# A change to a kernel

A Trainium2 kernel in raw Bass. Each change is traced through the code before it is run; then its result is given, and at the end why.

## The inputs

From the reference program:

~~~python
D_MODEL = 2048
BATCH = 1
SEQ = 256
DEPTH = 1
PLE_DIM = 256
ATTN_HEADS = 16
ATTN_KV_HEADS = 4
ATTN_HEAD_DIM = 64
ATTN_GROUP = ATTN_HEADS // ATTN_KV_HEADS
ATTN_Q_WIDTH = ATTN_HEADS * ATTN_HEAD_DIM
ATTN_KV_WIDTH = ATTN_KV_HEADS * ATTN_HEAD_DIM
WINDOW = 128
ATTN_BLOCK = 128
ROPE_THETA = 10000.0
HGRN_WIDTH = D_MODEL // 2
HGRN_EXPAND = 128
HGRN_HEADS = HGRN_WIDTH // HGRN_EXPAND
HGRN_DK = HGRN_EXPAND
HGRN_DV = HGRN_WIDTH // HGRN_HEADS
HGRN_CHUNK = 64
D_FF = ((8 * D_MODEL + 3 * 256 - 1) // (3 * 256)) * 256
RMS_EPS = 1e-6
IN_SIZES = (ATTN_Q_WIDTH, ATTN_KV_WIDTH, ATTN_KV_WIDTH,
            HGRN_HEADS * HGRN_DK, HGRN_HEADS * HGRN_DK, HGRN_HEADS * HGRN_DV, HGRN_HEADS * HGRN_DV,
            D_MODEL, D_MODEL)
IN_WIDTH = sum(IN_SIZES)
DEPTH_2 = 2
D_FOURIER = D_MODEL // 2
FOURIER_GROUPS = 8
FOURIER_GROUP_DIM = D_FOURIER // FOURIER_GROUPS
V_HEAD_DIM = 128
D_ATTN = D_MODEL // 2
N_HEADS = D_ATTN // V_HEAD_DIM
QK_NOPE_DIM = 128
def setup_inputs(seed=0):
    out = dict(first_inputs(seed))
    for name, value in second_inputs(seed + 1).items():
        if name != "x":
            out[name + "_2"] = value
    return out
def setup_inputs(seed=0):
    import zlib
    import numpy as np
    out = dict(_drawn_inputs(seed))
    spreads = {}
    factors = {'attn_sinks': 3.077,
     'hgrn_gnorm': 3.795,
     'g_mix_post': 3.887,
     'g_ffn_pre': 3.934,
     'g_ffn_post': 5.387,
     'g_ple_pre': 8.0,
     'g_ple_post': 5.672,
     'b_ada_2': 8.0,
     'q_norm_2': 8.0,
     'w_q_b_2': 4.884,
     'kv_norm_2': 8.0}
    for name, (base, spread) in spreads.items():
        noise = np.random.default_rng([zlib.crc32(name.encode()), seed]).standard_normal(out[name].shape)
        drawn = base * np.exp(spread * noise) if base else spread * noise
        out[name] = __import__('jax').numpy.asarray(drawn.astype(out[name].dtype))
    for name, factor in factors.items():
        out[name] = (out[name] * factor).astype(out[name].dtype)
    return out
~~~

## The kernel

This version passes the check below. Parts that the changes do not touch are left out, as marked.

~~~python
from contextlib import ExitStack
from collections import deque
import numpy as np
import concourse.bass as bass
from concourse import mybir
F32 = mybir.dt.float32
F32R = mybir.dt.float32r
I32 = mybir.dt.int32
ALU = mybir.AluOpType
ACTF = mybir.ActivationFunctionType
AX = mybir.AxisListType
P = 128
D = 2048
DFF = 5632
NRAW = 4
NSPL = 4
LEAD = 3
SLACK = 4.5
EPS = 1e-6
MAGIC = 12582912.0
ALPHA = 4.0 ** 0.25
TWO_PI = 2.0 * np.pi
# ... lines 23 to 26 left out
LEVELS = (64, 32, 16, 8, 4, 2, 1)
K_ID, K_U, K_ONE, K_AM, K_HM = 0, 128, 256, 384, 640
K_IF = K_HM + 64 * len(LEVELS)
K_MH = K_IF + 32
K_N = K_MH + 4
# ... lines 32 to 94 left out
FPARTS = ((0, 4), (4, 8), (8, 11))
# ... lines 96 to 110 left out
def program(nc, A, out):
    es = ExitStack()
    with es:
        def sb(name, shape, dt=F32):
            return es.enter_context(nc.sbuf_tensor(name, shape, dt))
        def sem(name):
            return es.enter_context(nc.semaphore(name))
        CST = sb("cst", [P, K_N])
        COLS = sb("cols", [P, 80])
        BCOL = sb("bcol", [P, 96])
        MOD = sb("mod", [P, 96])
        ROPE = sb("rope", [P, 2, 2, 2, 32])
        ST = sb("st", [P, 256])
        RAW = sb("raw", [P, NRAW, 1024])
        WH = sb("wh", [P, NSPL, 1024], F32R)
        WL = sb("wl", [P, NSPL, 1024], F32R)
        HH = sb("hh", [P, 16, 256], F32R)
        HL = sb("hl", [P, 16, 256], F32R)
        AH = sb("ah", [P, 16, 256], F32R)
        AL = sb("al", [P, 16, 256], F32R)
        AR = sb("arena", [P, 88 * 256])
        BANK = [es.enter_context(nc.psum_tensor(f"bank{i}", [P, 512], F32)) for i in range(8)]
        queue = {n: [] for n in ("pe", "act", "dve", "pool", "sp")}
        esem = {n: sem(f"s_{n}") for n in ("pe", "act", "dve", "pool")}
        count = dict.fromkeys(esem, 0)
        dsem = {}
        def flatten(ws):
            o = []
            for w in ws:
                if isinstance(w, list):
                    o += flatten(w)
                elif w is not None:
                    o.append(w)
            return o
        clock = dict.fromkeys(("pe", "act", "dve", "pool", "sp", "dma"), 0.0)
        at_ = {}
        def size(ap):
            n = 1
            for d in ap.shape[1:]:
                n *= d
            return n
        def put(eng, f, waits, sig=True, cost=0.1):
            flat = flatten(waits)
            end = max([clock[eng]] + [at_[w] + 0.1 for w in flat if w in at_]) + cost
            clock[eng] = end
            tok = None
            if sig:
                count[eng] += 1
                tok = (esem[eng], count[eng])
                at_[tok] = end + 0.15
            queue[eng].append((f, flat, esem[eng] if sig else None, 1))
            return tok
        def dma(eng, dst, src, s, waits):
            flat = flatten(waits)
            if s not in dsem:
                dsem[s] = [sem(f"d_{s}"), 0]
            dsem[s][1] += 16
            queue[eng].append((lambda e: e.dma_start(dst, src), flat, dsem[s][0], 16))
            clock["dma"] = max([clock["dma"]] + [at_[w] for w in flat if w in at_]) + size(dst) * 4 * dst.shape[0] / 360e3
            tok = (dsem[s][0], dsem[s][1])
            at_[tok] = clock["dma"] + 2.0
            return tok
        def now():
            return [(esem[n], count[n]) for n in esem if count[n]]
        def vcost(eng, ap):
            return 0.1 + size(ap) * (0.0025 if eng == "pool" else 0.00105)
        def mm(o, l, r, start, stop_, *w, sig=False, skip=False):
            return put("pe", lambda e: e.matmul(o, l, r, start=start, stop=stop_, skip_group_check=skip), w, sig,
                       size(r) / 2400.0 * (4 if r.dtype == F32 else 1) + 0.003)
        IDN = CST[:, K_ID:K_ID + P]
        ONES = CST[:, K_ONE:K_ONE + P]
        def tr(o, i, *w, sig=False, idn=None):
            idn = IDN if idn is None else idn
            return put("pe", lambda e: e.transpose(o, i, idn), w, sig, 0.12)
        def act(o, i, f, *w, scale=1.0, bias=None, accum=None):
            def g(e):
                k = {}
                if bias is not None:
                    k["bias"] = bias
                if accum is not None:
                    k["accum_out"] = accum
                return e.activation(o, i, f, scale=scale, **k)
            return put("act", g, w, cost=0.2 + size(o) / 1250.0)
        def tt(o, a, b, op, *w, eng="dve"):
            return put(eng, lambda e: e.tensor_tensor(o, a, b, op), w, cost=vcost(eng, o))
        def ts(o, a, s1, s2, op0, op1, *w, eng="dve"):
            if op1 is None:
                return put(eng, lambda e: e.tensor_scalar(o, a, s1, None, op0), w, cost=vcost(eng, o))
            return put(eng, lambda e: e.tensor_scalar(o, a, s1, s2, op0, op1), w, cost=vcost(eng, o))
        def stt(o, a, s, b, op0, op1, *w):
            return put("dve", lambda e: e.scalar_tensor_tensor(out=o, in0=a, scalar=s, in1=b, op0=op0, op1=op1), w,
                       cost=vcost("dve", o))
        def cp(o, i, *w, eng="dve"):
            if eng == "act":
                return act(o, i, ACTF.Copy, *w)
            return put(eng, lambda e: e.tensor_copy(o, i), w, cost=vcost(eng, o))
        def red(o, i, op, *w, negate=False):
            return put("dve", lambda e: e.tensor_reduce(o, i, AX.X, op, negate=negate), w, cost=vcost("dve", i))
        def kb(off, size):
            return AR[:, off * 256:(off + size) * 256]
        st_at = [0]
        def stat(n):
            o = st_at[0]
            if o + n > 256:
                o = 0
            st_at[0] = o + n
            return ST[:, o:o + n]
        def finish():
            blk = es.enter_context(nc.Block())
            def run(eng, name):
                seen = {}
                for f, waits, s, inc in queue[name]:
                    need = {}
                    for sm, v in waits:
                        need[id(sm)] = (sm, max(v, need.get(id(sm), (sm, 0))[1]))
                    for k, (sm, v) in need.items():
                        if seen.get(k, 0) < v:
                            eng.wait_ge(sm, v)
                            seen[k] = v
# ... lines 230 to 233 left out
            def _(e):
                run(e, "sp")
                if "out" in dsem:
                    e.wait_ge(dsem["out"][0], dsem["out"][1])
            @blk.gpsimd
            def _(e):
                run(e, "pool")
            @blk.scalar
            def _(e):
                run(e, "act")
            @blk.vector
            def _(e):
                run(e, "dve")
            @blk.tensor
            def _(e):
                run(e, "pe")
        acc_free = [[], []]
        free = deque([4, 5, 6, 7])
        bank_rel = {n: [] for n in range(4, 8)}
        def give(n, tok):
            bank_rel[n] = [tok]
            free.append(n)
        chain = deque()
        sides = []
        quick = deque()
        def step(g):
            try:
                next(g)
                return True
            except StopIteration:
                return False
        force = [False]
        def ready(*toks):
            while not force[0] and any(at_.get(t, 0) > clock["pe"] for t in flatten(toks)):
                yield
        def banks(n, *toks):
            yield from ready(*toks)
            while len(free) < n:
                yield
            return [free.popleft() for _ in range(n)]
        def emitted():
            return sum(len(q) for q in queue.values())
        def step_all(cond=None):
            for _ in range(8):
                n = emitted()
                while quick and not step(quick[0]):
                    quick.popleft()
                if cond is not None and cond():
                    return
                for g in ([chain[0]] if chain else []) + list(sides):
                    if not force[0] and max(clock["dve"], clock["act"]) > clock["pe"] + SLACK:
                        return
                    if not step(g):
# ... lines 287 to 294 left out
        def until(cond):
            n = 0
            while not cond():
                force[0] = n > 0
                step_all(cond)
                n += 1
                assert n < 5000, "stuck"
            force[0] = False
        def idle():
            until(lambda: not chain and not sides)
        CS = kb(48, 4)[:, 0:2 * 258].rearrange("p (k n) -> p k n", k=2)
        CC = kb(52, 1)
        WF = kb(53, 4).rearrange("p (g n) -> p g n", g=8)
        AB = kb(80, 8).rearrange("p (s g n) -> p s g n", s=2, g=8)
        def prefetch(l, rel):
# ... lines 310 to 314 left out
            def mixes():
                for s in range(2):
                    for g in (0, 4):
                        (bk,) = yield from banks(1, t_c)
                        t = mm(BANK[bk][:, :], CC[:, s * P:(s + 1) * P], WF[:, g:g + 4, :].rearrange("p g n -> p (g n)"),
                               True, True, t_c, bank_rel[bk], sig=True)
                        yield
                        t = cp(AB[:, s, g:g + 4, :].rearrange("p g n -> p (g n)"), BANK[bk][:, :], t, rel, eng="act")
                        give(bk, t)
                tk["ab"] = t
# ... lines 325 to 327 left out
            def __init__(self, hi, lo):
                self.hi, self.lo = hi, lo
                self.tok = [None] * 16
                self.read = [None] * 16
        H, Y = Split(HH, HL), Split(AH, AL)
# ... lines 333 to 335 left out
        STG = kb(2, 1)[0:16, 0:128]
        t_stg = dma("sp", STG, A["g_mix_pre"].rearrange("a (r c) -> (a r) c", c=P), "stg", [])
        t_x = [dma("sp", X0[:, :, 0:512], xd[:, :, 0:512], "x0", [])]
        STK, STB = kb(0, 1)[:, 0:128], kb(0, 1)[:, 128:256]
# ... lines 340 to 347 left out
        NSTK = at
        t_stk = dma("pool", STB[0:96, :], A["b_ada_2"].rearrange("a (r c) -> (a r) c", c=P), "stk", [])
        POSI, POSF = kb(1, 1)[0:4, 0:128].bitcast(I32), kb(1, 1)[0:4, 128:256]
# ... lines 351 to 356 left out
        POS = ST[:, 248:252]
        LBR = kb(32, 8).rearrange("p (a n) -> p a n", a=2)
        SINK = ST[:, 232:248]
        GN = ST[:, 96:224]
        st_lim = 96
        def stat(n):
            o = st_at[0]
            if o + n > st_lim:
                o = 0
            st_at[0] = o + n
            return ST[:, o:o + n]
        WORK = {}
# ... lines 369 to 375 left out
        stream = stream_of(blocks)
        where = [n for n, it in enumerate(stream) if it[0] == "g"]
        ptr = [0]
        raw_rel = []
        split_tok = []
        unit_tok = []
        ADA = [kb(80, 4), kb(84, 4)]
        ada_rel = [None, None]
        ada_prev = [None]
        ada_n = [0]
        mod_tok = {}
        t_ccol = [None]
        def ada_reduce(l, c, buf, tok):
            o = MOD[:, 48 * l + 8 * c:48 * l + 8 * c + 8]
            for h in range(2):
                (bk,) = yield from banks(1, tok)
                for j in range(4):
                    t = tr(BANK[bk][:, j * P:(j + 1) * P], ADA[buf][:, (4 * h + j) * P:(4 * h + j + 1) * P],
                           tok if j == 0 else None, bank_rel[bk] if j == 0 else None, sig=(j == 3))
                if h:
                    ada_rel[buf] = t
                yield
                t = red(o[:, 4 * h:4 * h + 4], BANK[bk][:, :].rearrange("p (j n) -> p j n", j=4), ALU.add, t)
                give(bk, t)
            t = tt(o, o, BCOL[:, 48 * l + 8 * c:48 * l + 8 * c + 8], ALU.add, t)
            if c in (2, 3):
                t = ts(o, o, 1.0, None, ALU.add, None, t)
            mod_tok[l, c] = t
        def take_item():
            i = ptr[0]
            ptr[0] += 1
# ... lines 407 to 423 left out
            else:
# ... lines 425 to 430 left out
                if k == 0:
                    assert ada_n[0] < 32 or ada_rel[buf] is not None
                    tl = ts(ADA[buf], raw, cc, None, ALU.mult, None, t, t_ccol[0], ada_rel[buf])
                    ada_rel[buf] = None
# ... lines 435 to 443 left out
        CCOL = COLS[:, 48:64]
        def block(name, operand, kts, evac, *args, early=None):
# ... lines 446 to 454 left out
            for u in range(0, nk, 2):
                kk = min(2, nk - u)
                g = gu[0]
                lim = where[min(g + LEAD, len(where) - 1)]
                while ptr[0] <= lim:
                    take_item()
                for q in range(kk):
# ... lines 462 to 477 left out
                    operand.read[kts[u + q]] = t
                gu[0] += 1
                step_all()
            def done(tok):
                acc_free[a] = [tok]
            if early is not None:
                quick.append(early(acc, t, done, *args))
            (sides if name == "pproj" else chain).append(evac(acc, t, done, *args))
        def tr_split(nat, toks, dst, kts, scale=None, bias=None, tmp=None, tmp_rel=None, res=None):
            if not isinstance(toks, list):
                toks = [toks]
            parts = []
            for k0 in range(0, len(kts), 2):
                kk = kts[k0:k0 + 2]
                if not parts:
                    (bk,) = yield from banks(1, toks)
                elif free:
                    (bk,) = yield from banks(1)
                else:
                    for z in parts:
                        put_split(*z)
                    parts = []
                    (bk,) = yield from banks(1)
                b = BANK[bk]
                for q in range(len(kk)):
                    for m in range(2):
                        f = q == 0 and m == 0
                        t = tr(b[:, q * 256 + m * P:q * 256 + (m + 1) * P],
                               nat[:, m, (k0 + q) * P:(k0 + q + 1) * P],
                               toks if f else None, bank_rel[bk] if f else None,
                               sig=(q == len(kk) - 1 and m == 1))
                if res is not None:
                    res["pe"] = t
                parts.append((bk, t, dst, kk, k0, scale, bias, tmp, tmp_rel))
            yield
# ... lines 513 to 515 left out
        def put_split(bk, t, dst, kk, k0, scale, bias, tmp, tmp_rel):
# ... lines 517 to 521 left out
            if bias is not None:
                T = tmp[(k0 // 2) % 2]
                r = tmp_rel.get((k0 // 2) % 2)
                for q in range(n):
                    o = T[:, q * 256:(q + 1) * 256]
# ... lines 527 to 531 left out
                T = T.rearrange("p (k t) -> p k t", k=2)[:, 0:n, :]
# ... lines 533 to 548 left out
        BNS = ST[:, 96:144].rearrange("p (m c s) -> p m c s", m=2, c=4)
        def bn_stats(m, c, src, *w):
            return put("dve", lambda e: e.bn_stats(BNS[:, m, c, :], src[:, m, c * 512:(c + 1) * 512]), w,
                       cost=0.6)
        def rstd_of(ss, n, *w):
            m = ss.shape[1]
            s, r = stat(m), stat(m)
            t = red(s, ss, ALU.add, *w)
            t = ts(s, s, 1.0 / n, EPS, ALU.mult, ALU.add, t)
            t = tt(r, s, CST[:, K_MH:K_MH + m], ALU.pow, t, eng="pool")
            return r, t
        JUNK = kb(58, 2)
        junk = {"a": None}
        def square_sum(src, accum, *w):
            n = src.shape[-1]
            o = JUNK[:, 0:n]
            junk["a"] = act(o, src, ACTF.Square, *w, junk["a"], accum=accum)
            return junk["a"]
        t_id = t_cst
        def cols_gen():
            tp = cp(POSF, POSI, t_pos)
            yield from next_unit()
            bk = free.popleft()
            tr(BANK[bk][:, 0:NSTK], STK[0:NSTK, :], t_stk, t_id, bank_rel[bk], idn=CST[0:NSTK, K_ID:K_ID + NSTK])
            tr(BANK[bk][:, 128:224], STB[0:96, :], idn=CST[0:96, K_ID:K_ID + 96])
            t = tr(BANK[bk][:, 256:260], POSF, tp, idn=CST[0:4, K_ID:K_ID + 4], sig=True)
            t1 = cp(COLS[:, 0:NSTK], BANK[bk][:, 0:NSTK], t)
            cp(BCOL[:, :], BANK[bk][:, 128:224], t)
# ... lines 577 to 580 left out
        def cols_of(name, l=0):
            o = col[name, l]
            return [COLS[:, o + i:o + i + 1] for i in range(min(16, NSTK - o))]
        GM = ST[:, 0:16]
        bk = free.popleft()
# ... lines 586 to 589 left out
        x_rd = []
        force[0] = True
        def x_part(c, res):
            yield from tr_split(X0[:, :, c * 512:(c + 1) * 512], [t_x[c], t_gm], H, list(range(4 * c, 4 * c + 4)),
                                scale=[GM[:, 4 * c + i:4 * c + i + 1] for i in range(4)], res=res)
        def x_load(c):
            cs = slice(c * 512, (c + 1) * 512)
            t_x.append(dma("sp", X0[:, :, cs], xd[:, :, cs], f"x{c}", []))
        for _ in x_part(0, {}):
            pass
        force[0] = False
        take_item()
        take_item()
# ... lines 603 to 611 left out
        def x_rest():
            for c in (1, 2, 3):
                res = {}
                yield from x_part(c, res)
            x_rd.append(res["pe"])
        chain.append(x_rest())
        SS = ST[:, 224:232].rearrange("p (m c) -> p m c", m=2)
# ... lines 619 to 624 left out
        def next_unit():
            g = gu[0]
            while gu[0] == g and not force[0]:
                yield
        def x_stats():
            for m in range(2):
                for c in range(4):
                    t = square_sum(X0[:, m, c * 512:(c + 1) * 512], SS[:, m, c:c + 1], t_x[c])
                    if c % 2:
                        yield from next_unit()
            x_rd.append(t)
            r, t = rstd_of(SS, D, t, t_cst2)
            t = cp(R1, r, t, t_gm)
            first["r1"] = t
            first["nr1"] = ts(NR1, R1, -1.0, None, ALU.mult, None, t)
        def tables():
# ... lines 641 to 643 left out
            RW = kb(40, 2)
# ... lines 645 to 668 left out
        chain.append(tables())
        def rope(nat, heads, ta, tb, outv, s, toks, rel):
            t_o = None
            for m in range(2):
# ... lines 673 to 686 left out
        AQT = kb(56, 8).rearrange("p (b s t) -> p b s t", b=2, s=4)
        AKT = kb(64, 2).rearrange("p (b t) -> p b t", b=2)
        AV = kb(66, 2).rearrange("p (m n) -> p m n", m=2)
        TA = kb(40, 4).rearrange("p (m n) -> p m n", m=2)
        TB = kb(44, 4).rearrange("p (m n) -> p m n", m=2)
        TC = kb(68, 4).rearrange("p (m n) -> p m n", m=2)
# ... lines 693 to 698 left out
            def outv(m):
                def f(a, bb):
                    o = TA[:, m, :].rearrange("p (g k z n) -> p k g z n", g=4, k=2, z=2)
                    a5 = a.rearrange("p (k g) z n -> p k g z n", k=2)
                    b5 = bb.rearrange("p (k g) z n -> p k g z n", k=2)
                    return [(o[:, :, :, z, :], a5[:, :, :, z, :], b5[:, :, :, z, :], op)
                            for z, op in ((0, ALU.subtract), (1, ALU.add))]
                return f
# ... lines 707 to 729 left out
            def outv(m):
                def f(a, bb):
                    o = TA[:, m, 0:256].rearrange("p (h z n) -> p h z n", z=2, n=32)
                    return [(o[:, :, z, :], a[:, :, z, :], bb[:, :, z, :], op)
                            for z, op in ((0, ALU.subtract), (1, ALU.add))]
                return f
# ... lines 736 to 754 left out
        ON = kb(48, 8).rearrange("p (m n) -> p m n", m=2)
        on_tok = {}
        def attention(half):
            S = kb(72 + 8 * half, 4).rearrange("p (h k) -> p h k", h=4)
            PT = kb(76 + 8 * half, 4)
# ... lines 760 to 843 left out
        QT = kb(0, 8).rearrange("p (h t) -> p h t", h=8)
        KT = kb(8, 8).rearrange("p (h t) -> p h t", h=8)
        BT = kb(16, 8).rearrange("p (h t) -> p h t", h=8)
        V = kb(24, 8).rearrange("p (m n) -> p m n", m=2)
        HG = kb(32, 8).rearrange("p (m n) -> p m n", m=2)
# ... lines 849 to 863 left out
        chain.append(lb_gen())
        def tpose(src, toks, dsts, rd, eng, scale=None, rel=None):
            for s0 in (0, 2):
                (bk,) = yield from banks(1, toks)
# ... lines 868 to 918 left out
        def ev_hq(acc, tok, done, b):
            for m in range(2):
                t = act(TA[:, m, :], acc[m][:, :], ACTF.Silu, tok, first["r1"], first["rope"], tfree["A"], scale=R1[:, m:m + 1])
            done(t)
            yield
            rd = {}
            yield from tpose(TA, t, QT[:, 4 * b:4 * b + 4, :], rd, "act", scale=float(128 ** -0.5), rel=stk_read)
            tfree["A"] = [rd["pe"]]
            hg_tok["q", b] = rd["tok"]
        def ev_to(acc, tok, done, dst, func, rr, key, rel):
            for m in range(2):
                t = act(dst(m), acc[m][:, :], func, tok, rel(), scale=rr[:, m:m + 1])
            done(t)
            hg_tok[key] = t
            yield
# ... lines 934 to 945 left out
        def hgrn(b):
            E = kb(64 + 4 * b, 4)
            S = kb(72 + 4 * b, 4).rearrange("p (h m t) -> p h m t", h=4, m=2)
            X = kb(80 + 2 * b, 2).rearrange("p (h t) -> p h t", h=4)
# ... lines 950 to 956 left out
                def cut(z):
                    w = z.rearrange("p h t -> p (h t)").rearrange("p (n z l) -> p n z l", z=2, l=L)
                    return w[:, :, 0, :], w[:, :, 1, :]
# ... lines 960 to 1029 left out
            O = E.rearrange("p (m n) -> p m n", m=2)
# ... lines 1031 to 1042 left out
            SQ = S.rearrange("p h m t -> p (h m t)")
# ... lines 1044 to 1060 left out
        GA = kb(40, 16).rearrange("p (m n) -> p m n", m=2)
        gb_place = [kb(56, 4), kb(60, 4), kb(0, 4), kb(4, 4)]
        GB = [z.rearrange("p (m n) -> p m n", m=2) for z in gb_place]
# ... lines 1064 to 1074 left out
        XR = kb(64, 16).rearrange("p (m n) -> p m n", m=2)
        ph3 = now()
        t_x2 = [dma("pool", XR[:, m, :], xd[:, m, :], f"xr{m}", [ph3]) for m in range(2)]
        def ev_a(acc, tok, done, n):
            for m in range(2):
                o = GA[:, m, n * 512:(n + 1) * 512]
                t = tt(o, acc[m][:, :], o, ALU.mult, tok, hg_tok["ga", n])
            done(t)
            hg_tok["ma", n] = t
            yield
# ... lines 1085 to 1102 left out
        YR = kb(16, 16).rearrange("p (m n) -> p m n", m=2)
        GR = kb(32, 8)
        row_rel = [ph3]
        y_tok = {}
        def ev_post(acc, tok, done, n, t_row):
            rel = now() if n == 0 else None
            for m in range(2):
                t1 = square_sum(acc[m][:, :], SS[:, m, n:n + 1], tok, rel)
                t = tt(YR[:, m, n * 512:(n + 1) * 512], acc[m][:, :], GR[:, n * 512:(n + 1) * 512], ALU.mult,
                       tok, t1, t_row, rel)
            done(t)
            y_tok[n] = [t, t1]
            yield
# ... lines 1116 to 1154 left out
        def row_load(name, l, place, key, rel):
            return dma("pool", place, A[name][l:l + 1, :].partition_broadcast(P).rearrange("p a n -> p (a n)"),
                       key, [rel])
        def clear(op):
            for k in range(16):
                op.tok[k] = None
# ... lines 1161 to 1167 left out
        G_ = [kb(0, 4).rearrange("p (m n) -> p m n", m=2), kb(4, 4).rearrange("p (m n) -> p m n", m=2)]
        U_ = [kb(8, 4).rearrange("p (m n) -> p m n", m=2), kb(12, 4).rearrange("p (m n) -> p m n", m=2)]
        E_ = kb(40, 16).rearrange("p (m n) -> p m n", m=2)
# ... lines 1171 to 1173 left out
        def ev_gate(acc, tok, done, c):
            for m in range(2):
                t = act(G_[c % 2][:, m, :], acc[m][:, :], ACTF.Silu, tok, g_free[c % 2], frel,
                        scale=R1[:, m:m + 1])
            gk[c] = t
            done(t)
            yield
        def ev_up(acc, tok, done, c, kt0):
            for m in range(2):
                t = stt(U_[c % 2][:, m, :], acc[m][:, :], R1[:, m:m + 1], G_[c % 2][:, m, :], ALU.mult,
                        ALU.mult, tok, gk[c], u_free[c % 2], frel)
            done(t)
            g_free[c % 2] = [t]
            yield
            res = {}
            yield from tr_split(U_[c % 2], t, H, list(range(kt0, kt0 + 4)), res=res)
            u_free[c % 2] = [res["pe"]]
# ... lines 1191 to 1215 left out
        for part, (p0, p1) in enumerate(FPARTS):
# ... lines 1217 to 1221 left out
            if part == 2:
                PN = kb(56, 2).rearrange("p (m n) -> p m n", m=2)
# ... lines 1224 to 1234 left out
        def ev_p(acc, tok, done, n):
            for m in range(2):
                t = cp(E_[:, m, n * 512:(n + 1) * 512], acc[m][:, :], tok, eng="act")
            e_tok[n] = t
            done(t)
            yield
# ... lines 1241 to 1245 left out
        def ev_pg(acc, tok, done, n):
            G = G_[n % 2]
# ... lines 1248 to 1268 left out
        def layer(l, bn_tok, tk):
            x_tok = now()
            t_c = tk["c"]
            MV = ST[:, 144:148].rearrange("p (m s) -> p m s", m=2)
            LR, NM, VE = ST[:, 148:150], ST[:, 150:152], ST[:, 152:154]
            def ln_of(t):
                for m in range(2):
                    t = put("dve", lambda e, m=m: e.bn_aggr(MV[:, m, :], BNS[:, m, :, :].rearrange("p c s -> p (c s)")), [t])
                t = ts(VE, MV[:, :, 1], EPS, None, ALU.add, None, t)
                t = tt(LR, VE, CST[:, K_MH:K_MH + 2], ALU.pow, t, eng="pool")
                return stt(NM, MV[:, :, 0], -1.0, LR, ALU.mult, ALU.mult, t)
# ... lines 1280 to 1283 left out
            TX = [kb(0, 4).rearrange("p (m n) -> p m n", m=2), kb(4, 4).rearrange("p (m n) -> p m n", m=2)]
            TT2 = [kb(8, 2), kb(10, 2)]
            tmp_rel = {}
            def pre():
# ... lines 1288 to 1290 left out
                def norm(n):
                    cs = slice(n * 512, (n + 1) * 512)
                    tn[n] = [act(TX[n % 2][:, 0, :], XR[:, 0, cs], ACTF.Identity, t, rd[n % 2],
                                 scale=LR[:, 0:1], bias=NM[:, 0:1]),
                             ts(TX[n % 2][:, 1, :], XR[:, 1, cs], LR[:, 1:2], NM[:, 1:2], ALU.mult, ALU.add,
                                t, rd[n % 2], eng="pool")]
                norm(0)
                for n in range(4):
# ... lines 1299 to 1301 left out
                    yield from tr_split(TX[n % 2], tn[n] + t_mod + x_tok, H, list(range(4 * n, 4 * n + 4)),
                                        scale=sc1[4 * n:4 * n + 4], bias=sh[4 * n:4 * n + 4], tmp=TT2,
                                        tmp_rel=tmp_rel, res=res)
                    rd[n % 2] = [res["pe"]]
            clear(H)
            clear(Y)
            chain.append(pre())
            FY = kb(12, 8).rearrange("p (m n) -> p m n", m=2)
            CU = [kb(37, 2), kb(39, 2)]
            def ev_u(acc, tok, done, n):
                for m in range(2):
                    t = cp(FY[:, m, n * 512:(n + 1) * 512], acc[m][:, :], tok, x_tok, eng="act")
                tk["u", n] = t
                done(t)
                yield
            def fourier():
                cu_rel = [x_tok, x_tok]
                while ("u", 1) not in tk or "ab" not in tk:
                    yield
                for g2 in range(4):
                    for g in (2 * g2, 2 * g2 + 1):
                        (bk,) = yield from banks(1, tk["u", 0], tk["u", 1])
                        for k in range(2):
                            t = mm(BANK[bk][:, 0:258], FY[:, k, g * P:(g + 1) * P], CS[:, k, :], k == 0, k == 1,
# ... lines 1326 to 1334 left out
                        yield
                    (bk,) = yield from banks(1, tc)
                    for g in (2 * g2, 2 * g2 + 1):
                        for m in range(2):
# ... lines 1339 to 1349 left out
            QN = kb(29, 8).rearrange("p (h t) -> p h t", h=8)
            QR = kb(20, 4).rearrange("p (h t) -> p h t", h=4)
            KR = [kb(24, 1), kb(11, 1)]
            VN = kb(54, 8).rearrange("p (m n) -> p m n", m=2)
            ZT = kb(80, 4).rearrange("p (m n) -> p m n", m=2)
            TQ = kb(0, 4).rearrange("p (m n) -> p m n", m=2)
            TR_ = kb(4, 4).rearrange("p (m n) -> p m n", m=2)
            TS = kb(8, 4).rearrange("p (m n) -> p m n", m=2)
            KN = kb(45, 8).rearrange("p (h t) -> p h t", h=8)
            fr = {"q": None, "r": None}
            SQ2 = ST[:, 156:158].unsqueeze(2)
            RQ, RK = ST[:, 160:162], ST[:, 162:164]
            VQ = ST[:, 164:166]
            def rms2(ss, n, out_, t):
                t = ts(VQ, ss, 1.0 / n, EPS, ALU.mult, ALU.add, t)
                return tt(out_, VQ, CST[:, K_MH:K_MH + 2], ALU.pow, t, eng="pool")
            def ev_cq(acc, tok, done):
                pr = now()
                for m in range(2):
                    act(TQ[:, m, :], acc[m][:, :], ACTF.Copy, tok, pr)
                    t = square_sum(acc[m][:, :], SQ2[:, m, :], tok)
                done(t)
                yield
                tk["rq"] = rms2(ST[:, 156:158], 512, RQ, t)
                res = {}
                yield from tr_split(TQ, t, Y, [8, 9, 10, 11], scale=cols_of("q_norm_2", l), res=res)
                fr["q"] = [res["pe"], tk["rq"]]
            def ev_ckv(acc, tok, done):
                for m in range(2):
# ... lines 1379 to 1384 left out
                def outv(m):
                    def f(a, bb):
                        o = TS[:, m, 128:256].rearrange("p (d z n) -> p d z n", d=2, z=2)
                        return [(o[:, d, z, :], a[:, 0, z, :], bb[:, 0, z, :], op) for d in range(2)
                                for z, op in ((0, ALU.subtract), (1, ALU.add))]
                    return f
                yield from rope(TR_[:, :, 256:320], 1, TS[:, :, 0:64], TS[:, :, 64:128], outv, 1, [t], x_pre[0])
                t_o = rope.tok
                (bk,) = yield from banks(1, t_o)
                for m in range(2):
                    t = tr(BANK[bk][:, m * P:(m + 1) * P], TS[:, m, 128:256], t_o, bank_rel[bk], sig=(m == 1))
                yield
                t0 = put("dve", lambda e: e.memset(KR[0][64:P, :], 0.0), [x_tok])
                t1 = put("dve", lambda e: e.memset(KR[1][0:64, :], 0.0), [x_pre[0]])
                cp(KR[0][0:64, :], BANK[bk][0:64, 0:256], t, x_tok, eng="act")
                t2 = cp(KR[1][64:P, :], BANK[bk][64:P, 0:256], t, x_pre[0], eng="act")
                give(bk, t2)
                tk["kr"] = [t0, t1, t2]
                fr["q"] = [t, t2]
            TQ2 = [kb(0, 3).rearrange("p (m n) -> p m n", m=2), kb(3, 3).rearrange("p (m n) -> p m n", m=2)]
            TK = kb(6, 2).rearrange("p (m n) -> p m n", m=2)
            TP = kb(86, 2).rearrange("p (m n) -> p m n", m=2)
            tq_rel, tk_rel, tp_rel = [None, None], [None], [None]
            def out_qb(acc, tok, done, j):
                while "kr" not in tk:
                    yield
                for m in range(2):
                    t = act(TQ2[j % 2][:, m, :], acc[m][:, 0:384], ACTF.Copy, tok, tk["rq"], fr["q"], tk["kr"],
                            tq_rel[j % 2], scale=RQ[:, m:m + 1])
                done(t)
                tk["tq", j] = t
            def ev_qb(acc, tok, done, j):
                while ("tq", j) not in tk or "fy_now" not in tk:
                    yield
                t = tk["tq", j]
                v = TQ2[j % 2].rearrange("p m (h n) -> p m h n", h=2)
                (bk,) = yield from banks(1, t)
                for h in range(2):
                    for m in range(2):
                        tp = tr(BANK[bk][:, h * 256 + m * P:h * 256 + (m + 1) * P], v[:, m, h, 0:P], t, bank_rel[bk],
                                sig=(h == 1 and m == 1))
                for m in range(2):
                    a = TP[:, m, 0:128].rearrange("p (h z n) -> p h z n", h=2, z=2)
                    b = TP[:, m, 128:256].rearrange("p (h z n) -> p h z n", h=2, z=2)
                    src = v[:, m, :, 128:192].rearrange("p h (z n) -> p h z n", z=2)
                    sn = ROPE[:, 1, 0, m, :].unsqueeze(1).to_broadcast([P, 2, 32])
                    cs = ROPE[:, 1, 1, m, :].unsqueeze(1).to_broadcast([P, 2, 32])
                    for z in range(2):
                        tt(a[:, :, z, :], src[:, :, z, :], cs, ALU.mult, t, tp_rel[0], tk["fy_now"])
                        t3 = tt(b[:, :, z, :], src[:, :, 1 - z, :], sn, ALU.mult)
                    for z, op in ((0, ALU.subtract), (1, ALU.add)):
                        t_o = tt(a[:, :, z, :], a[:, :, z, :], b[:, :, z, :], op, t3)
                tq_rel[j % 2] = [tp, t_o]
                yield
                t2 = cp(QN[:, 2 * j:2 * j + 2, :].rearrange("p h t -> p (h t)"), BANK[bk][:, :], tp, x_tok, eng="act")
                give(bk, t2)
                (bk,) = yield from banks(1, t_o)
                for m in range(2):
                    tp = tr(BANK[bk][:, m * P:(m + 1) * P], TP[:, m, 0:128], t_o, bank_rel[bk], sig=(m == 1))
                tp_rel[0] = [tp]
                yield
                t2 = cp(QR[:, j, :], BANK[bk][:, 0:256], tp, x_tok, eng="act")
                give(bk, t2)
                tk["qn", j] = t2
            def out_kvb(acc, tok, done, j):
                while "kr" not in tk or "fy_now" not in tk:
                    yield
                for m in range(2):
                    v = acc[m][:, :].rearrange("p (h s n) -> p h s n", h=2, s=2)
                    act(TK[:, m, :].rearrange("p (h n) -> p h n", h=2), v[:, :, 0, :], ACTF.Copy, tok, tk["rk"],
                        fr["q"], tk["kr"], tk_rel[0], scale=RK[:, m:m + 1])
                    t = act(VN[:, m, 256 * j:256 * (j + 1)].rearrange("p (h n) -> p h n", h=2), v[:, :, 1, :],
                            ACTF.Copy, tk["fy_now"], junk["a"], scale=RK[:, m:m + 1])
                done(t)
                tk["v", j] = t
            def ev_kvb(acc, tok, done, j):
                while ("v", j) not in tk:
                    yield
                t = tk["v", j]
                (bk,) = yield from banks(1, t)
                for h in range(2):
                    for m in range(2):
                        tp = tr(BANK[bk][:, h * 256 + m * P:h * 256 + (m + 1) * P], TK[:, m, h * P:(h + 1) * P], t,
                                bank_rel[bk], sig=(h == 1 and m == 1))
                tk_rel[0] = [tp]
                yield
                t2 = cp(KN[:, 2 * j:2 * j + 2, :].rearrange("p h t -> p (h t)"), BANK[bk][:, :], tp, tk["fy_now"],
                        eng="act")
                give(bk, t2)
                tk["kn", j] = t2
            YA = kb(37, 8).rearrange("p (m n) -> p m n", m=2)
            SCL = float(192 ** -0.5)
            def mla(half):
                PB = kb(25 + 2 * half, 2).rearrange("p (h k) -> p h k", h=2)
                PT = kb(62, 2) if half else kb(84, 2)
                rel, prel_ = tk["fy_now"] + x_tok, tk["fy_now"] + x_tok
                for j in range(4):
                    while ("kn", j) not in tk:
                        yield
                    n = half
                    (bk,) = yield from banks(1, tk["qn", j], tk["kn", j])
                    t = None
                    for i in range(2):
                        h = 2 * j + i
                        o = BANK[bk][:, i * 256:(i + 1) * 256]
                        mm(o, QN[:, h, n * P:(n + 1) * P], KN[:, h, :], True, False,
                           [tk["qn", j], tk["kn", j], tk["kr"]], bank_rel[bk])
                        t = mm(o, QR[:, j, n * P:(n + 1) * P], KR[i], False, True, t, sig=True)
                    yield
# ... lines 1494 to 1503 left out
                    t_s = put("dve", lambda e, rs=rs, sm=sm: e.reciprocal(rs, sm), [t2])
                    (bk,) = yield from banks(1, t2)
                    for i in range(2):
                        for k in range(2):
                            tp = tr(BANK[bk][:, (2 * i + k) * P:(2 * i + k + 1) * P], PB[:, i, k * P:(k + 1) * P],
                                    t2, bank_rel[bk], sig=(i == 1 and k == 1))
                    rel = [tp]
                    yield
                    t = cp(PT, BANK[bk][:, :], tp, prel_)
                    give(bk, t)
                    yield
                    (bk,) = yield from banks(1, t)
                    for i in range(2):
                        h = 2 * j + i
                        for k in range(2):
                            tp = mm(BANK[bk][:, i * P:(i + 1) * P], PT[:, (2 * i + k) * P:(2 * i + k + 1) * P],
                                    VN[:, k, h * P:(h + 1) * P], k == 0, k == 1, [t, tk["v", j]], bank_rel[bk],
                                    sig=(i == 1 and k == 1))
                    prel_ = [tp]
                    yield
                    t = tt(YA[:, n, j * 256:(j + 1) * 256].rearrange("p (h n) -> p h n", h=2),
                           BANK[bk][:, 0:256].rearrange("p (h n) -> p h n", h=2),
                           rs.unsqueeze(2).to_broadcast([P, 2, P]), ALU.mult, tp, t_s, tk["fy_now"])
                    give(bk, t)
                    tk["ya", n, j] = t
                    yield
            s2 = [0]
            def stat2(n):
                o = s2[0]
                s2[0] = (o + n) % 24
                return ST[:, 166 + o:166 + o + n]
# ... lines 1535 to 1539 left out
            def note():
                while "fy" not in tk:
                    yield
                tk["fy_now"] = now()
            sides.append(note())
            zrel = [None]
            def ev_zf(acc, tok, done, n):
                while "fy_now" not in tk:
                    yield
                if n == 0:
                    zrel[0] = tk["fy_now"]
                for m in range(2):
                    t = act(ZT[:, m, :], acc[m][:, :], ACTF.Silu, tok, zrel[0])
# ... lines 1553 to 1559 left out
            def ev_za(acc, tok, done, n):
# ... lines 1561 to 1563 left out
                yield
                while any(("ya", m, j) not in tk for m in range(2) for j in (2 * n, 2 * n + 1)):
                    yield
                cs = slice(n * 512, (n + 1) * 512)
# ... lines 1568 to 1572 left out
            for z in range(2):
# ... lines 1574 to 1577 left out
                if z == 0:
                    until(lambda: "fy_now" in tk)
                    sides.append(mla(0))
                    sides.append(mla(1))
# ... lines 1582 to 1587 left out
            GW, LG, LB = kb(0, 8), kb(32, 8), kb(40, 8)
            Z = kb(16, 16).rearrange("p (m n) -> p m n", m=2)
            DG = kb(8, 1)[0:16, 0:128]
            def gate_row():
                (bk,) = yield from banks(1)
                t = tr(BANK[bk][0:16, 0:P], MOD[:, 48 * l + 32:48 * l + 48], t_mod, bank_rel[bk], sig=True)
                yield
                t = cp(DG, BANK[bk][0:16, 0:P], t, wrel, eng="act")
                give(bk, t)
                t = dma("sp", A["g_row"][l].rearrange("(r c) -> r c", c=P), DG, f"gr{l}", [t])
                tk["gw"] = dma("sp", GW, A["g_row"][l:l + 1, :].partition_broadcast(P).rearrange("p a n -> p (a n)"),
                               f"gw{l}", [t, wrel])
            sides.append(gate_row())
            late = {}
            y_tk = {}
            def ev_o(acc, tok, done, n):
                while "za_done" not in tk or "gw" not in tk:
                    yield
                cs = slice(n * 512, (n + 1) * 512)
# ... lines 1607 to 1615 left out
            def note2():
                tk["za_done"] = now()
                late["g"] = row_load("ln_g_2", l, LG, "rowg", tk["za_done"])
                late["b"] = row_load("ln_b_2", l, LB, "rowb", tk["za_done"])
                late["mix"] = prefetch(1, tk["za_done"]) if l == 0 else None
                return
                yield
# ... lines 1623 to 1629 left out
            def norm(n):
                for m in (0, 1):
                    cs = slice(n * 512, (n + 1) * 512)
                    tn[n, m] = act(Z[:, m, cs], Z[:, m, cs], ACTF.Identity, t0, scale=LR[:, m:m + 1],
                                   bias=NM[:, m:m + 1])
# ... lines 1635 to 1657 left out
_INS = ["x", "p", "positions", "g_mix_pre", "w_in", "attn_sinks", "hgrn_lb_logits", "hgrn_gnorm",
# ... lines 1659 to 1662 left out
def kernel(**inputs):
# ... lines 1664 to 1669 left out
    for name, a in data.items():
        arrays[f"in_{name}"] = a
        aps[name] = nc.dram_tensor(f"in_{name}", a.shape, mybir.dt.from_np(a.dtype), kind="ExternalInput").ap()
    aps["lb_row"] = nc.dram_tensor("lb_row", (2, 1024), F32, kind="Internal").ap()
    aps["g_row"] = nc.dram_tensor("g_row", (2, 2048), F32, kind="Internal").ap()
    o = nc.dram_tensor("out_0", (1, 256, 2048), F32, kind="ExternalOutput").ap()
# ... lines 1676 to 1678 left out
~~~

## The check

Each version is built for the chip and then run in the instruction-level simulator with its race detector on. The run must end, and the outputs must be finite and agree with the reference within bounds. A version can fail by a data race, a semaphore race, a deadlock, NaN or inf, wrong values, a read of memory that it has not written, or a refusal by the build. The simulator fills memory that was never written with NaN and refuses most reads of bytes that still belong to an earlier tile.

## Change 1, to the kernel above

~~~diff
--- before.py
+++ after.py
@@ -263,11 +263,11 @@
             except StopIteration:
                 return False
         force = [False]
-        def ready(*toks):
-            while not force[0] and any(at_.get(t, 0) > clock["pe"] for t in flatten(toks)):
-                yield
-        def banks(n, *toks):
-            yield from ready(*toks)
+        def ready(*toks, late=0.0):
+            while not force[0] and any(at_.get(t, 0) + late > clock["pe"] for t in flatten(toks)):
+                yield
+        def banks(n, *toks, late=0.0):
+            yield from ready(*toks, late=late)
             while len(free) < n:
                 yield
             return [free.popleft() for _ in range(n)]
@@ -388,7 +388,7 @@
         def ada_reduce(l, c, buf, tok):
             o = MOD[:, 48 * l + 8 * c:48 * l + 8 * c + 8]
             for h in range(2):
-                (bk,) = yield from banks(1, tok)
+                (bk,) = yield from banks(1, tok, late=6.0)
                 for j in range(4):
                     t = tr(BANK[bk][:, j * P:(j + 1) * P], ADA[buf][:, (4 * h + j) * P:(4 * h + j + 1) * P],
                            tok if j == 0 else None, bank_rel[bk] if j == 0 else None, sig=(j == 3))
@@ -490,7 +490,7 @@
             for k0 in range(0, len(kts), 2):
                 kk = kts[k0:k0 + 2]
                 if not parts:
-                    (bk,) = yield from banks(1, toks)
+                    (bk,) = yield from banks(1, toks, late=2.5)
                 elif free:
                     (bk,) = yield from banks(1)
                 else:
~~~

### Trace

1. The hunks in order.
- Hunk 1: `ready` and `banks` gain `late=0.0`; the test becomes `at_.get(t, 0) + late > clock["pe"]`. It touches only Python-side emission timing and the order of pops from `free` (banks 4 to 7).
- Hunk 2: `ada_reduce` calls `banks(1, tok, late=6.0)` for h = 0 and 1. It touches `ADA[buf]` (kb 80-84, 84-88), `ada_rel`, `MOD`, `mod_tok`.
- Hunk 3: the first bank of `tr_split` uses `late=2.5`. It touches `H`/`Y` tokens, `res["pe"]` and the release tokens built from it (`u_free`, `rd`, `fr`, `x_rd`).
No instruction, shape, operand or allocation is added or removed; the emission order changes.

2. Hunk 1, other callers. With `late=0.0` the condition equals the old one. A token missing from `at_` now counts as time `late`, but `put` and `dma` both write `at_[tok]`, and `flatten` drops `None`. Nothing changes for these callers.

3. Can the delay stall emission for ever? `ready` exits on `force[0]`, and `until` sets `force[0] = n > 0` from its second round. In `block`, `clock["pe"]` advances with each unit of matmuls: cost `size(r)/2400 + 0.003`, about 0.22 for 512 columns. So 2.5 is about a dozen matmuls and 6.0 about 28. The start-up `x_part(0, {})` loop runs under `force[0] = True`, so it does not spin. Emission ends.

4. Bank handling. A bank is popped only after `ready` returns, and the first `tr` waits on `bank_rel[bk]`, set in `give`. For `tr_split` with 4 k-tiles: k0 = 0 takes a bank late, k0 = 2 takes one if `free`, else flushes `parts`. The pop order changes; every first write still carries the release token. `cols_gen` pops `free.popleft()` without a length test, after `next_unit()`. `x_rest` comes earlier in the chain and holds at most two banks at a time, so four banks are unlikely to be exhausted there.

5. Semaphores. Tokens are `(esem[eng], count[eng])`, assigned at emission, and a wait can only name a token already emitted. Any emission order therefore gives an acyclic wait graph with monotone counts. No DMA semaphore gains a second transfer from the diff. Deadlock and semaphore races at run time do not follow from these lines.

6. Hunk 2, reuse of `ADA`. Does the next write to `ADA[buf]` overtake the delayed transposes? The write is `ts(ADA[buf], raw, cc, ..., ada_rel[buf])` followed by `ada_rel[buf] = None`; the release is `if h: ada_rel[buf] = t`. The guard is `assert ada_n[0] < 32 or ada_rel[buf] is not None`. With two buffers and 16 k-steps per group (2048/128, `CCOL` has 16 columns), group 0 covers n = 0-15 on one buffer, group 1 n = 16-31 on the other, and group 2 at n = 32 needs group 0's release. Between the end of group 0 and n = 32 lie 16 ada items plus the weight units interleaved with them. If the reduce is still pending, the assert fires in Python and the build is refused; a race is excluded by this line. Only h = 0 pays the 6.0, since the same `tok` is long past at h = 1. A unit of 2 k-tiles × 2 m, with hi/lo passes, costs about 1 to 3, so 6.0 is a few units against a group spacing of 16 items. The assert probably holds; `stream_of`, `take_item` and `block` are partly left out, so the spacing cannot be counted.

7. Hunk 2, consumers of `mod_tok`. `pre` and `gate_row` wait on `t_mod`, built in left-out lines. A missing dictionary key would raise at build time rather than race. `ZT`, `AB` and `TP` share kb 80-88; their writes wait on `now()` snapshots or `rel`, which cover the ada transposes only if those were emitted earlier. The last reduce slipping past such a snapshot is possible; the deciding lines are left out.

8. Hunk 3, release tokens. In `ev_up`, `u_free[c % 2] = [res["pe"]]` is set after `tr_split` finishes; `ev_up` for c+2 reads it. Both sit in `chain`, and `step_all` steps only `chain[0]`, so c finishes before c+2 starts. `pre` sets `rd[n % 2]` sequentially in one generator. The `fr["q"]` that `out_qb` in `quick` reads is the one `ev_ckv` sets in the chain in the same step as "kr"; `out_qb` first spins on `"kr" not in tk`. `x_rd.append(res["pe"])` ends `x_rest`, ahead of `tables` in the chain. These orders survive any delay.

9. Accumulator backlog. A longer-lived `chain[0]` delays the next `evac`, hence `done`. How `block` waits on `acc_free[a]` and `operand.tok` is left out; `until`, and `clear` resetting tokens to `None`, are the printed machinery for such waiting. `now()` snapshots taken in `sides` (`note`) could miss a delayed chain instruction; `note` waits for `"fy"`, while `ev_cq`/`ev_ckv` progress relative to it may shift.

10. Weighing. No fault is certain on the printed lines. Possible ones, in order: the `ada_rel` assert at build time, then a data race from a `now()` snapshot missing delayed work in kb 80-88. The riskiest access is the rewrite of `ADA[buf]`, closed by the wait on `ada_rel[buf]` and its assert. The forecast is a pass.

Verdict before the run: it passes the check (chance of passing: 70 in 100).

### Result

The version failed with a data race.

~~~text
RaceCondition: Single-core race (core 0)
WRITE(arena) without proper synchronization with prior op READ(arena) which is PE instruction #7577, but this WRITE is only synchronized with PE instructions through #7562.
Prior Instruction I-17092 :  PE Matmult out=[dt.float32@bank6_set:[[512, 128], [1, 128]]] in=[dt.float32@cst_set:[[1124, 128], [1, 128]], dt.float32@arena_set+1536:[[22528, 128], [1, 128]]] start_tensor_calc=True stop_tensor_calc=True is_transpose=True tile_size=(128, 128) tile_position=(0, 0) 
Current Instruction I-4435 : ACT Activation out=[dt.float32@arena_set+1536:[[22528, 128], [1, 256]]] in=[dt.float32@bank2_set:[[512, 128], [256, 2], [1, 128]], 0, dt.float32@st_set+162:[[256, 128], [1, 1]], 0] func=ActivationFunctionType.Copy  update:S[s_act]++1
~~~

## Trying a fix

The WRITE is `out_kvb`'s ACT copy into `TK[:, 0, :]`: kb(6) starts at 1536, and `st+162` is `RK`. The READ, PE #7577, fits `ev_kvb`'s first transpose of an earlier `TK`. `out_kvb` runs in `quick`, `ev_kvb` in `chain`. `step_all` drains `quick` first, so once "kr" and "fy_now" exist, `out_kvb(j)` can be emitted before `ev_kvb(j-1)` sets `tk_rel[0]`. It reads the old value, and PE coverage ends at #7562, likely its own matmuls. `late=2.5` in `tr_split` lets `chain` fall behind. A repair must order emission: `out_kvb(j)` after `ev_kvb(j-1)`, marked by "kn". `out_qb` has the same slip two steps apart through `tq_rel[j % 2]`; "qn" marks it. Mending the consumers keeps the delay.

~~~diff
--- before.py
+++ after.py
@@ -1407,5 +1407,5 @@
             tq_rel, tk_rel, tp_rel = [None, None], [None], [None]
             def out_qb(acc, tok, done, j):
-                while "kr" not in tk:
+                while "kr" not in tk or (j > 1 and ("qn", j - 2) not in tk):
                     yield
                 for m in range(2):
@@ -1448,5 +1448,5 @@
                 tk["qn", j] = t2
             def out_kvb(acc, tok, done, j):
-                while "kr" not in tk or "fy_now" not in tk:
+                while "kr" not in tk or "fy_now" not in tk or (j > 0 and ("kn", j - 1) not in tk):
                     yield
                 for m in range(2):
~~~

Each overwrite of `TK` or `TQ2` is now emitted after the release token of its last readers is stored, so its wait names them. Both queues follow block order, so of the quick items the awaited chain item depends only on earlier ones, and no cycle arises on the printed lines. The risks are a "stuck" assert in left-out scheduling lines, or a second race from a `now()` snapshot that the first race hid. Neither outweighs the direct match with the message. Chance of passing: 80 in 100.

The patched version passed the check.

The pass confirms that the two gates together clear the race and finish emission; neither gate was tested alone, and nothing was run on a chip. The patch cures the `TK` fault but orders more than needed: "kn" and "qn" are set after later copies, while `tk_rel[0]` and `tq_rel[j % 2]` are set before a `yield`. Both `late` values stay, and the runs do not show which of them let `ev_kvb` fall behind: naming `late=2.5` alone was an inference. No message named `TQ2`, so the gate in `out_qb` rests on reading the code. That `out_kvb` and `out_qb` sit in `quick` rests on `block` calls left out.

## Why change 1 failed

Rule, from the code: a wait names only the token held at emission, so the setter of a release token has to be emitted before its reader. Before the change only emission timing put `ev_kvb` first in the pair reported. A chip is exposed too: per the Trainium skill, "Trainium Architecture — The Big Picture", engines synchronize only through semaphores, so `KN` could receive group j's keys for j-1.

The trace in hindsight. Step 8 listed only the release tokens `u_free`, `rd`, `fr["q"]` and `x_rd` and closed with "These orders survive any delay." It visited `out_qb` for `fr["q"]` but never `tk_rel[0]`, nor `tq_rel`, which `out_qb` itself reads. The message touches none of the orders that step 8 names; the gap is in what its list leaves out.

Step 2's "Nothing changes for these callers" holds for the test inside `ready` but misleads for `ev_kvb`: its `banks(1, t)` call is unchanged, yet it is reached later. Step 9 saw "A longer-lived `chain[0]`" and followed it only to accumulators and `now()` snapshots.

Step 10 was wrong to call the rewrite of `ADA[buf]` the riskiest access and to forecast a pass. The faults it ranked did not appear: the `ada_rel` assert did not fire, and the patched version passes with those lines and the kb 80-88 snapshots unedited.

To carry over. When a change delays generators in an emission-time scheduler, list every release token that one generator sets and another reads at emission, including those in untouched functions behind the delayed one. Check that a gate or the order of the queues forces the setter for the last use of the same buffer to have run before the reader, or that another wait of the reader covers that use.
